# A change to a kernel

A Trainium2 kernel in Tile for eight cores. Each change is traced through the code before it is run; then its result is given, and at the end why.

## The inputs

From the reference program:

~~~python
D_MODEL = 2048
BATCH = 1
SEQ = 256
DEPTH = 1
CHUNK = 64
N_META = 16
CONV_WIDTH = D_MODEL // 2
CONV_GROUPS = 8
CONV_KERNEL = 31
HEAD_DIM = 128
N_DELTA_HEADS = (D_MODEL // 2) // HEAD_DIM
DELTA_WIDTH = N_DELTA_HEADS * HEAD_DIM
SHORT_CONV = 4
MIX_WIDTH = CONV_WIDTH + DELTA_WIDTH
N_GROUPS = 4
EXPERTS_PER_GROUP = 8
N_EXPERTS = N_GROUPS * EXPERTS_PER_GROUP
TOP_K = 2
D_EXPERT = 512
EPS = 1e-6
IN_COLS = 2 * CONV_WIDTH + 4 * DELTA_WIDTH + 2 * N_DELTA_HEADS
kernel_name = 'hybrid_conformer_deltanet_hmoe'
_drawn_inputs = setup_float32
def setup_float32(seed: int = 0) -> dict:
    key = jax.random.key(0)
    ks = jax.random.split(key, 24)
    f32 = jnp.float32
    def nrm(k, shape, scale):
        return jax.random.normal(k, shape, f32) * scale
    dt = jnp.exp(jax.random.uniform(ks[9], (DEPTH, N_DELTA_HEADS), f32, math.log(1e-3), math.log(1e-1)))
    return {
        'x': nrm(ks[0], (BATCH, SEQ, D_MODEL), 1.0),
        'meta': nrm(ks[1], (N_META, D_MODEL), 1.0),
        'attn_norm': 1.0 + nrm(ks[2], (DEPTH, D_MODEL), 0.02),
        'w_in': nrm(ks[3], (DEPTH, D_MODEL, IN_COLS), D_MODEL ** -0.5),
        'conv_dw_w': nrm(ks[4], (DEPTH, CONV_KERNEL, CONV_WIDTH), CONV_KERNEL ** -0.5),
        'conv_dw_b': nrm(ks[5], (DEPTH, CONV_WIDTH), 0.02),
        'conv_ln_g': 1.0 + nrm(ks[6], (DEPTH, CONV_WIDTH), 0.02),
        'conv_ln_b': nrm(ks[7], (DEPTH, CONV_WIDTH), 0.02),
        'short_conv_w': nrm(ks[8], (DEPTH, SHORT_CONV, 3 * DELTA_WIDTH), SHORT_CONV ** -0.5),
        'a_log': jnp.log(jax.random.uniform(ks[10], (DEPTH, N_DELTA_HEADS), f32, 1.0, 16.0)),
        'dt_bias': dt + jnp.log(-jnp.expm1(-dt)),
        'delta_norm_g': 1.0 + nrm(ks[11], (DEPTH, HEAD_DIM), 0.02),
        'w_out': nrm(ks[12], (DEPTH, MIX_WIDTH, D_MODEL), MIX_WIDTH ** -0.5),
        'ffn_norm': 1.0 + nrm(ks[13], (DEPTH, D_MODEL), 0.02),
        'w_group': nrm(ks[14], (DEPTH, D_MODEL, N_GROUPS), D_MODEL ** -0.5),
        'b_group': nrm(ks[15], (DEPTH, N_GROUPS), 0.01),
        'w_router': nrm(ks[16], (DEPTH, D_MODEL, N_EXPERTS), D_MODEL ** -0.5),
        'b_router': nrm(ks[17], (DEPTH, N_EXPERTS), 0.01),
        'w_gate': nrm(ks[18], (DEPTH, N_EXPERTS, D_MODEL, D_EXPERT), D_MODEL ** -0.5),
        'w_up': nrm(ks[19], (DEPTH, N_EXPERTS, D_MODEL, D_EXPERT), D_MODEL ** -0.5),
        'w_down': nrm(ks[20], (DEPTH, N_EXPERTS, D_EXPERT, D_MODEL), D_EXPERT ** -0.5),
        'final_norm': 1.0 + nrm(ks[21], (D_MODEL,), 0.02),
    }
def setup_float32(seed=0):
    import zlib
    import numpy as np
    out = dict(_drawn_inputs(seed))
    spreads = {}
    factors = {'attn_norm': 3.403,
     'conv_ln_g': 12.531,
     'conv_ln_b': 24.536,
     'delta_norm_g': 3.714,
     'ffn_norm': 2.875,
     'b_group': 177.141,
     'b_router': 5.294,
     'final_norm': 21.144,
     'conv_dw_b': 3.368}
    for name, (base, spread) in spreads.items():
        noise = np.random.default_rng([zlib.crc32(name.encode()), seed]).standard_normal(out[name].shape)
        drawn = base * np.exp(spread * noise) if base else spread * noise
        out[name] = jnp.asarray(drawn.astype(out[name].dtype))
    for name, factor in factors.items():
        out[name] = (out[name] * factor).astype(out[name].dtype)
    return out
def setup_inputs():
    return {k: jnp.asarray(v).astype(jnp.bfloat16) for k, v in setup_float32(0).items()}
~~~

## The kernel

This version passes the check below. Parts that the changes do not touch are left out, as marked.

~~~python
import numpy as np
import ml_dtypes
from concourse import mybir
import concourse.bass as bass
F32 = mybir.dt.float32
F16 = mybir.dt.float16
BF16 = mybir.dt.bfloat16
I32 = mybir.dt.int32
U32 = mybir.dt.uint32
ACT = mybir.ActivationFunctionType
ALU = mybir.AluOpType
AX = mybir.AxisListType
ALL8 = [list(range(8))]
S8 = ("core_a", "core_b", "hbm")
EPS = 1e-6
C = 128
NOSYNC = mybir.DependencyInfo(mybir.DependencyClass.NoSync, mybir.DependencyReason.DATA)
SYNC = mybir.DependencyInfo(mybir.DependencyClass.Sync, mybir.DependencyReason.DATA)
def input_shard_spec():
    return {
        "conv_dw_w": (None, None, S8),
        "conv_dw_b": (None, S8),
        "conv_ln_g": (None, S8),
        "conv_ln_b": (None, S8),
        "w_router": (None, S8, None),
        "w_group": (None, S8, None),
        "a_log": (None, S8),
        "dt_bias": (None, S8),
        "w_out": (None, None, S8),
    }
def kernel(tc, ins, outs):
# ... lines 32 to 36 left out
    pid_dve = nc.vector.partition_id()
    def bc(ap, shape):
        return ap.broadcast_to(shape)
    ptab = nc.inline_tensor((1.0 * np.arange(8)).astype(np.float32).reshape(8, 1), name="pidtab")
    cst = tc.alloc_tile_pool(name="cst", bufs=1)
    wpool = tc.alloc_tile_pool(name="wpool", bufs=7)
    late = tc.alloc_tile_pool(name="late", bufs=1)
    ptp = tc.alloc_tile_pool(name="ptp", bufs=2, space=bass.MemoryType.PSUM)
    pmm = tc.alloc_tile_pool(name="pmm", bufs=4, space=bass.MemoryType.PSUM)
    pbk = tc.alloc_tile_pool(name="pbk", bufs=2, space=bass.MemoryType.PSUM)
    mx = tc.alloc_tile_pool(name="mx", bufs=1)
    def ps(shape, dt=F32, name="mm"):
        return pmm.tile(shape, dt, tag="mm", name=name)
    def pst_(shape, dt=F32, name="tp"):
        return ptp.tile(shape, dt, tag="tp", name=name)
    def slot16(name):
        return wpool.tile([128, 8192], BF16, tag="ws", name=name)
# ... lines 54 to 66 left out
    R_AN, R_SC = 0, 16
    R_FN, R_CW, R_CB, R_LG, R_LB, R_NG, R_FS = 28, 44, 75, 76, 77, 78, 79
    NV = 81
    vecA = mx.tile([16, 128], BF16, name="vecA")
    vecS = mx.tile([12, 128], BF16, name="vecS")
    warm2 = mx.tile([128, 512], BF16, name="warm2")
    w2_ = v.memset(warm2[:], 0.0)
    vecB = mx.tile([53, 128], BF16, name="vecB")
# ... lines 75 to 81 left out
    wbd = mx.tile([128, 16, 16], BF16, name="wbd")
    with nc.allow_non_contiguous_dma(reason="gate columns"):
        sy.dma_start(out=wbd[:], in_=ins["w_in"][0, :, 6144:6160].rearrange("(j p) c -> p j c", p=128))
    adt = cst.tile([128, 2], BF16, name="adt")
    GA, GB, Q, K, V, Z = range(6)
    def load_seg(sg):
        sy.dma_start(out=win[sg],
                     in_=ins["w_in"][0, :, bass.ds(pid_sp * 128 + 1024 * sg, 128)].rearrange("(j p) c -> p j c", p=128))
# ... lines 90 to 103 left out
    pidf = cst.tile([128, 1], F32, name="pidf")
    sy.dma_start(out=pidf[:], in_=ptab[bass.ds(pid_sp, 1), 0].partition_broadcast(128))
    wo = late.tile([128, 16, 256], BF16, tag="b8a", name="wo")
# ... lines 107 to 109 left out
    xres = late.tile([128, 2, 256], BF16, name="xres")
    sy.dma_start(out=xres[:], in_=ins["x"][0, :, bass.ds(pid_sp * 256, 256)].rearrange("(b p) d -> p b d", p=128))
    wrb = late.tile([128, 2, 36], BF16, name="wrb")
    sy.dma_start(out=wrb[:, :, 0:4], in_=ins["w_group"][0].rearrange("(j p) c -> p j c", p=128))
    sy.dma_start(out=wrb[:, :, 4:36], in_=ins["w_router"][0].rearrange("(j p) c -> p j c", p=128))
    biasb = late.tile([128, 36], BF16, name="biasb")
# ... lines 116 to 118 left out
    def wload(out_, in_, after=None):
        d = sy.dma_start(out=out_, in_=in_)
        k = 3 if deep[0] else 2
        if len(chain) >= k:
            tc.add_manual_dep(d.ins, chain[-k], SYNC, reason="bounded prefetch")
        if chain:
            tc.add_manual_dep(d.ins, chain[-1], NOSYNC, reason="order")
        if after is not None:
            tc.add_manual_dep(d.ins, after, SYNC, reason="exchange first")
        chain.append(d.ins.name)
    def load_gu(name, e, after=[None] * 4):
        w = slot16(f"{name}{e}")[:].rearrange("p (j f) -> p j f", j=16)
        for h in range(4):
            wload(w[:, 4 * h:4 * h + 4, :],
                  ins[name][0, bass.ds(pid_sp + 8 * e, 1), 512 * h:512 * h + 512, :].rearrange("o (j p) f -> p (o j) f", p=128), after[h])
        return w
    def load_dn(n):
        w = slot16(f"wd{n}")[:].rearrange("p (e j f) -> p e j f", e=4, j=4)
        for e in range(4):
            wload(w[:, e], ins["w_down"][0, bass.ds(pid_sp + 8 * e, 1), :, 512 * n:512 * n + 512].rearrange("o (j p) f -> p (o j) f", p=128))
        return w
    WG, WU = [None] * 4, [None] * 4
    WG[0] = load_gu("w_gate", 0)
    WU[0] = load_gu("w_up", 0)
    WG[1] = load_gu("w_gate", 1)
    last_pe = [None]
    def inorder(r):
        if last_pe[0] is not None:
            tc.add_manual_dep(r.ins, last_pe[0], NOSYNC, reason="PE order")
        last_pe[0] = r.ins.name
        return r
    def mm(out_, lhsT, rhs, start=True, stop=True):
        return inorder(pe.matmul(out_, lhsT=lhsT, rhs=rhs, start=start, stop=stop))
    def tr(out_, in_, ident):
        return inorder(pe.transpose(out_, in_, ident))
    def psb(shape, dt=F32, name="bk"):
        return pbk.tile(shape, dt, tag="bk", name=name)
    onef = cst.tile([128, 128], F32, name="onef")
    g.memset(onef[:], 1.0)
    idf = cst.tile([128, 128], F32, name="idf")
    idb = cst.tile([128, 128], BF16, name="idb")
    id16 = cst.tile([128, 128], F16, name="id16")
    for t_ in (idb, idf, id16):
        g.affine_select(out=t_[:], in_=onef[:], pattern=[[-1, 128]], compare_op=ALU.is_equal, fill=0.0, base=0, channel_multiplier=1)
    upf = cst.tile([128, 128], F32, name="upf")
    g.affine_select(out=upf[:], in_=onef[:], pattern=[[1, 128]], compare_op=ALU.is_ge, fill=0.0, base=0, channel_multiplier=-1)
    zf = mx.tile([128, 128], F32, tag="zt", bufs=1, name="zf")
    g.memset(zf[:], 0.0)
    neg = mx.tile([128, 128], F32, name="neg")
    g.affine_select(out=neg[:], in_=zf[:], pattern=[[1, 128]], compare_op=ALU.is_ge, fill=-1e30, base=0, channel_multiplier=-1)
    pos = mx.tile([128, 128], F32, name="pos")
    g.affine_select(out=pos[:], in_=zf[:], pattern=[[-1, 128]], compare_op=ALU.is_ge, fill=1e30, base=-1, channel_multiplier=1)
    bd = {b: mx.tile([128, 128], F16, name=f"bd{b}") for b in (16, 32, 64)}
    sel_tmp = mx.tile([128, 128], F32, tag="zt", bufs=1, name="sel_tmp")
# ... lines 173 to 178 left out
    bdsu = mx.tile([128, 128], F32, name="bdsu")
# ... lines 180 to 182 left out
    DM = {}
    for b, hi, lo in ((32, bd[32], bd[16]), (64, bd[64], bd[32])):
        DM[b] = mx.tile([128, 128], F16, name=f"dm{b}")
        g.tensor_tensor(out=DM[b][:], in0=lo[:], in1=hi[:], op=ALU.subtract)
    DM[128] = mx.tile([128, 128], F16, name="dm128")
    g.tensor_scalar(out=DM[128][:], in0=bd[64][:], scalar1=-1.0, scalar2=None, op0=ALU.add)
    nbd16 = mx.tile([128, 128], F16, name="nbd16")
    g.tensor_scalar(out=nbd16[:], in0=bd[16][:], scalar1=-1.0, scalar2=None, op0=ALU.mult)
    onem = cst.tile([128, 128], F32, name="onem")
    v.memset(onem[:], 1.0 / 128.0)
    oneb = cst.tile([128, 128], BF16, name="oneb")
    v.memset(oneb[:], 1.0)
    epst = cst.tile([128, 3], F32, name="epst")
    for k_, e_ in enumerate((EPS, EPS * EPS * 128.0, 4 * EPS)):
        v.memset(epst[:, k_:k_ + 1], e_)
    mhalf = cst.tile([128, 3], F32, name="mhalf")
    v.memset(mhalf[:], -0.5)
    def rsq(dst, src, scale, eps, shape, nm, after=None):
        x = cst.tile(shape, F32, name=nm + "x")
        i_ = v.tensor_scalar(out=x[:], in0=src, scalar1=scale, scalar2=eps, op0=ALU.mult, op1=ALU.add)
        if after is not None:
            tc.add_manual_dep(i_.ins, after.ins.name, NOSYNC, reason="order")
        return g.tensor_tensor(out=dst, in0=x[:], in1=mhalf[:, 0:shape[1]], op=ALU.pow)
    def rsq_wide(dst, p, eps):
        k = [EPS, EPS * EPS * 128.0, 4 * EPS].index(eps)
        return s.activation(out=dst, in_=p, func=ACT.Abs_reciprocal_sqrt, bias=epst[:, k:k + 1])
# ... lines 209 to 211 left out
    NPE = 11
    T_PE = list(range(0, NPE))
    T_DV = list(range(NPE, 24))
    T_PO = list(range(24, 31))
    s.preload_act_table_set("natural_log_exp_and_others")
    ss = mx.tile([128, 3], F32, name="ss")
# ... lines 218 to 221 left out
    tc.add_manual_dep(r0_.ins, w2_.ins.name, NOSYNC, reason="order")
    r1_ = s.activation(out=junk[:, 1, :], in_=xt[:, 1, :], func=ACT.Square, accum_out=ss[:, 2:3])
    vc = cst.tile([128, NV], F32, name="vc")
# ... lines 225 to 237 left out
        for jj in range(nj):
# ... lines 239 to 244 left out
    for j in range(16):
        if j in (7, 9, 11, 13, 15):
            prev_ = r1_ if j == 7 else last_uh
            last_uh = s.activation(out=uh[:, j, :], in_=pts[j], func=ACT.Copy, scale=vc[:, j:j + 1])
            tc.add_manual_dep(last_uh.ins, prev_.ins.name, NOSYNC, reason="order")
        else:
            prev_ = last_uv
            last_uv = v.tensor_scalar(out=uh[:, j, :], in0=pts[j], scalar1=vc[:, j:j + 1], scalar2=None, op0=ALU.mult)
            tc.add_manual_dep(last_uv.ins, prev_.ins.name, NOSYNC, reason="order")
    pvS_ = s.activation(out=vc[:, 16:28], in_=pvS[:], func=ACT.Copy)
    tc.add_manual_dep(pvS_.ins, last_uh.ins.name, NOSYNC, reason="order")
    rc = mx.tile([128, 3], F32, name="rc")
    rc_ = rsq(rc[:], ss[:], 1.0 / 2048, EPS, [128, 3], "r1", last_uv)
    for k in (4, 5, 6, 7, 8, 9, 10, 11, 0, 1, 2, 3):
        d_ = g.tensor_scalar(out=dsc[:, k, :], in0=idb[:], scalar1=vc[:, R_SC + k:R_SC + k + 1], scalar2=None, op0=ALU.mult)
        tc.add_manual_dep(d_.ins, rc_.ins.name, NOSYNC, reason="order")
    dr = mx.tile([128, 272], F32, tag="w1", bufs=1, name="dr")
# ... lines 262 to 264 left out
    OFF = [0, 16, 144]
# ... lines 266 to 272 left out
    def inproj(sg, two, p):
        for j in range(16):
            yield lambda j=j: mm(p[:], win[sg][:, j, :], uh[:, j, :], start=(j == 0), stop=(j == 15 and not two))
    def inproj_lo(sg, p):
        for j in range(16):
            yield lambda j=j: mm(p[:], win[sg][:, j, :], ul[:, j, :], start=False, stop=(j == 15))
    def run(it):
        for f in it:
            f()
# ... lines 282 to 298 left out
    bg = mx.tile([128, 3, 16], F32, name="bg")
    v.tensor_tensor(out=bg[:], in0=pbd[:], in1=bc(rc[:].unsqueeze(2), [128, 3, 16]), op=ALU.mult)
    adf = mx.tile([128, 2], F32, name="adf")
    tc.add_manual_dep(v.tensor_copy(adf[:], adt[:]).ins, last_dr.ins.name, NOSYNC, reason="order")
    bdt = mx.tile([128, 2, 3], F32, name="bdt")
    v.tensor_copy(bdt[:, 1, :], bg[:, :, bass.ds(pid_dve + 8, 1)].rearrange("p b c -> p (b c)"))
    v.tensor_scalar(out=bdt[:, 0, :], in0=bg[:, :, bass.ds(pid_dve, 1)].rearrange("p b c -> p (b c)"), scalar1=-80.0, scalar2=None, op0=ALU.max)
    m16 = mx.tile([128, 1], F32, name="m16")
    g.tensor_copy(m16[:], bd[16][:, 0:1])
    nega = mx.tile([128, 1], F32, name="nega")
    tc.add_manual_dep(s.activation(out=nega[:], in_=adf[:, 0:1], func=ACT.Exp).ins, last_uh.ins.name, NOSYNC, reason="order")
    t1 = mx.tile([128, 3], F32, name="t1")
    s.activation(out=t1[:], in_=bdt[:, 1, :], func=ACT.Abs, bias=adf[:, 1:2])
    t2 = mx.tile([128, 3], F32, name="t2")
    s.activation(out=t2[:], in_=t1[:], func=ACT.Exp, scale=-1.0)
    beta = mx.tile([128, 3], F32, name="beta")
    s.activation(out=beta[:], in_=bdt[:, 0, :], func=ACT.Exp, scale=-1.0)
    t3 = mx.tile([128, 3], F32, name="t3")
    ln_ = s.activation(out=t3[:], in_=t2[:], func=ACT.Ln, bias=1.0)
    def preload(name, after):
        i_ = s.preload_act_table_set(name)
        tc.add_manual_dep(i_.ins, after.ins.name, NOSYNC, reason="order")
        return i_
    preload("exp_and_others", ln_)
    gl = mx.tile([128, 3], F32, name="gl")
# ... lines 324 to 330 left out
    def short_pp(p, qi):
        pp = mx.tile([128, 275], F16, name=f"pp{qi}")
        g.memset(pp[:, 0:3], 0.0)
        v.tensor_tensor(out=pp[:, 3:275], in0=p[:], in1=rB[:], op=ALU.mult)
        return pp
    def short_conv(c, pp, qi):
        for k in range(4):
            yield lambda k=k: mm(c[:], dsc[:, 4 * qi + k, :], pp[:, k:k + 272], start=(k == 0), stop=(k == 3))
    def short_silu(c, qi):
        if qi != 1:
            y = mx.tile([128, 272], F16, name=f"y{qi}")
            s.activation(out=y[:], in_=c[:], func=ACT.Silu)
            return y
        th = mx.tile([128, 272], F32, tag="th", bufs=2, name=f"th{qi}")
        s.activation(out=th[:], in_=c[:], func=ACT.Tanh, scale=0.5)
        y = mx.tile([128, 272], F16, name=f"y{qi}")
        v.scalar_tensor_tensor(out=y[:], in0=th[:], scalar=1.0, in1=c[:], op0=ALU.add, op1=ALU.mult)
        return y
    res = {}
    UL = [12, 13, 14, 15] + list(range(12))
    def ul_part(j0, j1):
        for j in UL[j0:j1]:
            u_ = v.scalar_tensor_tensor(out=ul[:, j, :], in0=pts[j], scalar=vc[:, j:j + 1], in1=uh[:, j, :], op0=ALU.mult, op1=ALU.subtract)
            tc.add_manual_dep(u_.ins, last_uv.ins.name, SYNC, reason="order")
    def bulk_gen():
# ... lines 356 to 360 left out
        bB = mx.tile([128, 272], F32, name="bB")
# ... lines 362 to 364 left out
        aB = mx.tile([128, 272], F32, tag="w1", bufs=1, name="aB")
# ... lines 366 to 369 left out
        yhi = mx.tile([128, 286], BF16, name="yhi")
        ylo = mx.tile([128, 286], BF16, name="ylo")
        s.activation(out=yhi[:], in_=y32[:], func=ACT.Copy)
        g.tensor_tensor(out=ylo[:], in0=y32[:], in1=yhi[:], op=ALU.subtract)
        cb2 = mx.tile([128, 1], F32, name="cb2")
        v.tensor_scalar(out=cb2[:], in0=vc[:, R_CB:R_CB + 1], scalar1=2.0, scalar2=None, op0=ALU.mult)
        accD = mx.tile([128, 256], F32, name="accD")
        accP = mx.tile([128, 256], F32, name="accP")
        for i, k in enumerate(T_PO):
# ... lines 379 to 381 left out
            else:
                tmpP = mx.tile([128, 256], F32, tag="tmpP", bufs=2, name=f"tmpP{k}")
# ... lines 384 to 402 left out
        cv = mx.tile([128, 256], F32, tag="g1", bufs=4, name="cv")
# ... lines 404 to 410 left out
        cvc = mx.tile([128, 256], F32, tag="g1", bufs=4, name="cvc")
        v.tensor_tensor(out=cvc[:], in0=cv[:], in1=pmu[:], op=ALU.subtract)
        cs = mx.tile([128, 256], F32, tag="g1", bufs=4, name="cs")
# ... lines 414 to 423 left out
        zr = mx.tile([128, 256], F32, name="zr")
        v.tensor_tensor(out=zr[:], in0=pZ_[:, 16:272], in1=rB[:, 16:272], op=ALU.mult)
        zg = mx.tile([128, 256], F32, name="zg")
        s.activation(out=zg[:], in_=zr[:], func=ACT.Silu)
        res.update(zg=zg, cvc=cvc, pvr=pvr)
    def dv_taps(a, b):
        for i in range(a, b):
            k = T_DV[i]
            w = vc[:, R_CW + k:R_CW + k + 1]
            if i == 0:
                v.tensor_scalar(out=res["accD"][:], in0=res["y32"][:, k:k + 256], scalar1=w, scalar2=res["cb2"][:], op0=ALU.mult, op1=ALU.add)
            else:
                v.scalar_tensor_tensor(out=res["accD"][:], in0=res["y32"][:, k:k + 256], scalar=w, in1=res["accD"][:], op0=ALU.mult, op1=ALU.add)
    bulk = bulk_gen()
    def fill(n):
        for _ in range(n):
            f = next(bulk, None)
            if f is None:
                return
            f()
    pgc = pst_([128, 3], name="pgc")
    mm(pgc[:], upf[:], gl[:])
    gc = mx.tile([128, 3], F32, name="gc")
# ... lines 447 to 456 left out
    sqk = mx.tile([128, 272], BF16, name="sqk")
# ... lines 458 to 468 left out
    df = mx.tile([128, 3, 128], F32, tag="ua", bufs=1, name="df")
    v.tensor_tensor(out=df[:], in0=pgb[:], in1=bc(gc[:].unsqueeze(2), [128, 3, 128]), op=ALU.subtract)
    decT = xD[:, 0:384].rearrange("p (b c) -> p b c", b=3)
    decS = mx.tile([128, 3, 128], F32, name="decS")
    v.tensor_tensor(out=decS[:], in0=df[:], in1=bc(pos[:].unsqueeze(1), [128, 3, 128]), op=ALU.max)
    exps = [s.activation(out=decS[:], in_=decS[:], func=ACT.Exp, scale=-1.0)]
    kss = mx.tile([128, 3], F32, name="kss")
    v.tensor_scalar(out=kss[:], in0=pss[:], scalar1=4 * EPS, scalar2=None, op0=ALU.add)
    kr = mx.tile([128, 3], F32, name="kr")
    g.tensor_tensor(out=kr[:], in0=kss[:], in1=mhalf[:], op=ALU.pow)
    br2 = mx.tile([128, 3], F32, name="br2")
# ... lines 480 to 484 left out
    exps.append(s.activation(out=decT[:], in_=decT[:], func=ACT.Exp))
    egB = xD[:, 384:768].rearrange("p (b c) -> p b c", b=3)
    exps.append(s.activation(out=egB[:], in_=pgb[:], func=ACT.Exp))
    egc = mx.tile([128, 3], F32, name="egc")
    exps.append(s.activation(out=egc[:], in_=gc[:], func=ACT.Exp))
    kdc = mx.tile([128, 3], F32, name="kdc")
    kdc_ = s.activation(out=kdc[:], in_=df[:, :, 127], func=ACT.Exp)
    ld_ = preload("silu_and_others", kdc_)
    for x_ in exps:
        tc.add_manual_dep(ld_.ins, x_.ins.name, NOSYNC, reason="order")
    bgc = mx.tile([128, 3], F32, name="bgc")
    g.tensor_tensor(out=bgc[:], in0=br2[:], in1=egc[:], op=ALU.mult)
    hbeta = mx.tile([128, 3], F32, name="hbeta")
    g.tensor_tensor(out=hbeta[:], in0=beta[:], in1=kr[:], op=ALU.mult)
    DSm = {}
    for b in (32, 64, 128):
        DSm[b] = mx.tile([128, 2, 128], F16, name=f"DSm{b}")
# ... lines 502 to 504 left out
    P = mx.tile([128, 3, 128], F16, tag="P", bufs=3, name="P0")
# ... lines 506 to 510 left out
    Qm = mx.tile([128, 3, 128], F16, tag="Q", bufs=3, name="Q0")
    v.tensor_copy(Qm[:], pQT[:])
    Gs = mx.tile([128, 2, 128], F16, name="Gs")
    for b in range(2):
        s.activation(out=Gs[:, b], in_=pG[:, 1 + b, :], func=ACT.Copy, scale=br2[:, 1 + b:2 + b])
    E = {}
    for b in (32, 64, 128):
        E[b] = mx.tile([128, 2, 128], F16, name=f"E{b}")
# ... lines 519 to 522 left out
    kbg = mx.tile([128, 3, 128], F16, name="kbg")
    kd = mx.tile([128, 2, 128], F16, name="kd")
# ... lines 525 to 531 left out
    X = mx.tile([128, 3, 128], F16, tag="X", bufs=2, name="X1")
    v.tensor_tensor(out=X[:], in0=P[:], in1=idB, op=ALU.add)
    Zt = mx.tile([128, 3, 128], F16, tag="Z", bufs=2, name="Z1")
    v.tensor_tensor(out=Zt[:], in0=Qm[:], in1=idB, op=ALU.add)
    def mmn(p, lhs, rhs, n):
        for b in range(n):
            mm(p[:, b, :], lhs[:, b, :], rhs[:, b, :])
    def acc2(name, base, lhs, rhs, n):
        p = ps([128, n, 128], name=name)
        for b in range(n):
            mm(p[:, b, :], id16[:], base[:, b, :], start=True, stop=False)
            mm(p[:, b, :], lhs[:, b, :], rhs[:, b, :], start=False, stop=True)
        return p
    def upd(name, base, lhs, rhs, n):
        p = ps([128, n, 128], name=name)
        for b in range(n):
            mm(p[:, b, :], id16[:], base[:, b, :], start=True, stop=False)
            mm(p[:, b, :], lhs[:, b, :], rhs[:, b, :], start=False, stop=True)
        return p
    def square(st, P, Qm):
        pP = ps([128, 3, 128], name=f"pP{st}")
        mmn(pP, Qm, P, 3)
        pQ = ps([128, 3, 128], name=f"pQ{st}")
        mmn(pQ, P, Qm, 3)
        P2 = mx.tile([128, 3, 128], F16, tag="P", bufs=3, name=f"P{st + 1}")
        s.activation(out=P2[:], in_=pP[:], func=ACT.Copy)
        Q2 = mx.tile([128, 3, 128], F16, tag="Q", bufs=3, name=f"Q{st + 1}")
        v.tensor_copy(Q2[:], pQ[:])
        return P2, Q2
    def update(st, X, Zt, P, Qm):
        pX = upd(f"pX{st}", X, Qm, X, 3)
        X2 = mx.tile([128, 3, 128], F16, tag="X", bufs=2, name=f"X{st + 2}")
        v.tensor_copy(X2[:], pX[:])
        pZ = upd(f"pZ{st}", Zt, P, Zt, 3)
        Z2 = mx.tile([128, 3, 128], F16, tag="Z", bufs=2, name=f"Z{st + 2}")
        s.activation(out=Z2[:], in_=pZ[:], func=ACT.Copy)
        return X2, Z2
# ... lines 569 to 571 left out
    X, Zt = update(0, X, Zt, Pa, Qa)
    fill(2)
    Pc, Qc = square(2, Pb, Qb)
    X, Zt = update(1, X, Zt, Pb, Qb)
    fill(2)
    X, Zt = update(2, X, Zt, Pc, Qc)
    fill(8)
    ZM = Zt
    vn = mx.tile([128, 3, 128], F16, name="vn")
    vb = mx.tile([128, 3, 128], F16, name="vb")
    S = [None] * 2
    def meta_state():
# ... lines 584 to 595 left out
        S[0] = mx.tile([128, 128], F16, name="S0")
        s.activation(out=S[0][:], in_=pS0[:], func=ACT.Copy)
    X = X[:, 1:3, :]
    Zt = Zt[:, 1:3, :]
    for i, b in enumerate((32, 64, 128)):
        pp_ = ps([128, 2, 128], name=f"pp{b}")
        mmn(pp_, E[b], Zt, 2)
        Pp = mx.tile([128, 2, 128], F16, tag="Pp", bufs=2, name=f"Pp{b}")
# ... lines 604 to 610 left out
        Zn = mx.tile([128, 2, 128], F16, tag="Zn", bufs=2, name=f"Zn{b}")
        v.tensor_copy(Zn[:], pz[:])
        if b != 128:
# ... lines 614 to 616 left out
            Xn = mx.tile([128, 2, 128], F16, tag="Xn", bufs=2, name=f"Xn{b}")
            s.activation(out=Xn[:], in_=px[:], func=ACT.Copy)
            X = Xn[:]
# ... lines 620 to 628 left out
    ZT = [ZM[:, 0, :], Zt[:, 0, :], Zt[:, 1, :]]
# ... lines 630 to 632 left out
    nwT = mx.tile([128, 2, 128], F16, name="nwT")
# ... lines 634 to 638 left out
    intraT = mx.tile([128, 2, 128], F16, name="intraT")
    v.tensor_tensor(out=intraT[:], in0=pqk[:], in1=decT[:, 1:3, :], op=ALU.mult)
    qdT = mx.tile([128, 2, 128], F16, name="qdT")
    g.tensor_tensor(out=qdT[:], in0=yq[:, 16:272].rearrange("p (b t) -> p b t", b=2), in1=egB[:, 1:3, :], op=ALU.mult)
    qsq = mx.tile([128, 256], BF16, name="qsq")
    s.activation(out=qsq[:], in_=yq[:, 16:272], func=ACT.Square, scale=float(np.sqrt(128.0 * EPS)))
    fill(3)
    for b in (1, 2):
# ... lines 647 to 651 left out
        if b == 1:
            pst1 = ps([128, 128], name="pS1")
            mm(pst1[:], kd[:, 1, :], vn[:, 1, :])
            S[1] = mx.tile([128, 128], F16, name="S1")
# ... lines 656 to 662 left out
    def conv_tail():
        cvc, pvr = res["cvc"], res["pvr"]
        cr = mx.tile([128, 256], F32, tag="g1", bufs=4, name="cr")
        rsq_wide(cr[:], pvr[:], 4 * EPS)
        v.tensor_tensor(out=cvc[:], in0=cvc[:], in1=cr[:], op=ALU.mult)
        m32 = mx.tile([128, 256], F32, tag="g1", bufs=4, name="m32")
        s.activation(out=m32[:], in_=cvc[:], func=ACT.Silu, scale=vc[:, R_LG:R_LG + 1], bias=vc[:, R_LB:R_LB + 1])
        v.tensor_copy(mixc[:, 0, :], m32[:])
        v.tensor_tensor(out=mixc[:, 1, :], in0=m32[:], in1=mixc[:, 0, :], op=ALU.subtract)
        return cc.remote_dma_broadcast_einops(ec[:], mixc[:], remote_sem=sem_c, repeat="R p c t -> S p R c t")
    mixd = late.tile([128, 256], F16, name="mixd")
    mixc = late.tile([128, 2, 256], BF16, name="mixc")
    ed = late.tile([128, 8, 256], F16, tag="b4", name="ed")
    ec = late.tile([128, 8, 2, 256], BF16, tag="b8b", name="ec")
    e2 = late.tile([128, 2, 8, 256], BF16, name="e2")
    el = late.tile([128, 8, 74], F32, name="el")
# ... lines 679 to 684 left out
    osq = mx.tile([128, 256], BF16, name="osq")
# ... lines 686 to 689 left out
    of = mx.tile([128, 256], F32, name="of")
    v.scalar_tensor_tensor(out=of[:], in0=pof, scalar=vc[:, R_NG:R_NG + 1], in1=zg[:], op0=ALU.mult, op1=ALU.mult)
    orr = mx.tile([128, 256], F32, name="orr")
    rsq_wide(orr[:], pms[:], EPS * EPS * 128.0)
    last_mix = v.tensor_tensor(out=mixd[:], in0=of[:], in1=orr[:], op=ALU.mult)
    nd = cc.remote_dma_broadcast_einops(ed[:], mixd[:], remote_sem=sem_d, repeat="R p t -> S p R t")
    for i_ in range(14):
# ... lines 697 to 703 left out
    pmm = tc.alloc_tile_pool(name="pm2", bufs=6, space=bass.MemoryType.PSUM)
    mo = tc.alloc_tile_pool(name="mo", bufs=1)
# ... lines 706 to 715 left out
    h2 = late.tile([128, 2, 256], F32, name="h2")
    for b in range(2):
        v.tensor_tensor(out=h2[:, b, :], in0=ph[b][:], in1=xres[:, b, :], op=ALU.add)
    wrf = late.tile([128, 2, 36], F32, name="wrf")
    for j in range(2):
        w_ = v.tensor_scalar(out=wrf[:, j, :], in0=wrb[:, j, :], scalar1=vc[:, R_FS + j:R_FS + j + 1], scalar2=None, op0=ALU.mult)
        tc.add_manual_dep(w_.ins, last_mix.ins.name, NOSYNC, reason="DVE order")
# ... lines 723 to 726 left out
    h2T = mo.tile([128, 2, 2, 128], F32, tag="jt", name="h2T")
    v.tensor_copy(h2T[:, 0], ph2[:, 0])
    s.activation(out=h2T[:, 1], in_=ph2[:, 1], func=ACT.Copy)
    lgp = late.tile([128, 2, 37], F32, name="lgp")
    jk = mo.tile([128, 2, 256], F32, name="jk")
# ... lines 732 to 739 left out
    h2b = late.tile([128, 2, 256], BF16, name="h2b")
    preload("abs_reciprocal_sqrt_and_small", s.activation(out=h2b[:], in_=h2[:], func=ACT.Copy))
    nh = cc.remote_dma_broadcast_einops(e2[:], h2b[:], remote_sem=sem_h, repeat="R p c t -> S p c R t")
    cc.wait_inc(sem_l, nl, acquire=[el[:]])
    cc.wait_inc(sem_h, nh, acquire=[e2[:]])
    col.__exit__(None, None, None)
    WU[1] = load_gu("w_up", 1)
    WG[2] = load_gu("w_gate", 2, [ph_first, None, None, None])
    lg = mo.tile([128, 2, 37], F32, name="lg")
    lg_ = v.tensor_reduce(out=lg[:].rearrange("p b c -> p (b c)"), in_=el[:].rearrange("p r c -> p c r"), axis=AX.X, op=ALU.add)
    after = lg_.ins.name
    WU[2] = load_gu("w_up", 2, [None, after, None, None])
    deep[0] = True
    WG[3] = load_gu("w_gate", 3)
    for i_ in range(10):
        wp = pst_([128, 512], name="wp3")
        w_ = mm(wp[:], oneb[:], wo[:, 0:2, :])
        if i_ == 0:
            tc.add_manual_dep(w_.ins, lg_.ins.name, SYNC, reason="order")
    r2 = mo.tile([128, 2], F32, name="r2")
    preload("exp_and_others", s.activation(out=r2[:], in_=lg[:, :, 36], func=ACT.Abs_reciprocal_sqrt, scale=1.0 / 2048, bias=epst[:, 0:1]))
    lo = mo.tile([128, 2, 36], F32, name="lo")
    for b in range(2):
        v.scalar_tensor_tensor(out=lo[:, b, :], in0=lg[:, b, 0:36], scalar=r2[:, b:b + 1], in1=biasb[:], op0=ALU.mult, op1=ALU.add)
    gm = mo.tile([128, 2], F32, name="gm")
    v.tensor_reduce(out=gm[:], in_=lo[:, :, 0:4], axis=AX.X, op=ALU.max)
    pen = mo.tile([128, 2, 4], F32, name="pen")
    for b in range(2):
        pen_ = v.tensor_scalar(out=pen[:, b], in0=lo[:, b, 0:4], scalar1=gm[:, b:b + 1], scalar2=-1e30, op0=ALU.is_lt, op1=ALU.mult)
    gd = mo.tile([128, 2, 4], F32, name="gd")
    gd_ = v.tensor_tensor(out=gd[:], in0=lo[:, :, 0:4], in1=bc(gm[:].unsqueeze(2), [128, 2, 4]), op=ALU.subtract)
    ge = mo.tile([128, 2, 4], F32, name="ge")
    s.activation(out=ge[:], in_=gd[:], func=ACT.Exp)
    le = mo.tile([128, 2, 4, 8], F32, name="le")
    tc.add_manual_dep(gd_.ins, pen_.ins.name, NOSYNC, reason="order")
    v.tensor_tensor(out=le[:], in0=lo[:, :, 4:36].rearrange("p b (g e) -> p b g e", g=4), in1=bc(pen[:].unsqueeze(3), [128, 2, 4, 8]), op=ALU.add)
    top = mo.tile([128, 2, 8], F32, name="top")
    idx = mo.tile([128, 2, 8], U32, name="idx")
# ... lines 778 to 780 left out
    iot4 = mo.tile([128, 4], F32, name="iot4")
    g.iota(iot4[:], pattern=[[8, 4]], base=0, channel_multiplier=0, allow_small_or_imprecise_dtypes=True)
    g.tensor_scalar(out=iot4[:], in0=iot4[:], scalar1=pidf[:], scalar2=None, op0=ALU.add)
    iotC = mo.tile([128, C], F32, name="iotC")
    g.iota(iotC[:], pattern=[[1, C]], base=1, channel_multiplier=0, allow_small_or_imprecise_dtypes=True)
    upb = mo.tile([128, 128], BF16, name="upb")
    g.tensor_copy(upb[:], upf[:])
    oh = mo.tile([128, 2, 2, 4], F32, name="oh")
    v.tensor_tensor(out=oh[:], in0=bc(idx[:, :, 0:2].unsqueeze(3), [128, 2, 2, 4]),
                    in1=bc(iot4[:].unsqueeze(1).unsqueeze(1), [128, 2, 2, 4]), op=ALU.is_equal)
    an = mo.tile([128, 2], BF16, name="an")
    with nc.allow_low_precision(reason="counts 0 and 1 are exact"):
        v.tensor_reduce(out=an[:], in_=oh[:].rearrange("p b k e -> p b (k e)"), axis=AX.X, op=ALU.add)
    anb = an
    pr = ps([128, 2], name="pr")
    pe.matmul(pr[:, 0:1], lhsT=upb[:], rhs=anb[:, 0:1], start=True, stop=True)
    pe.matmul(pr[:, 1:2], lhsT=oneb[:], rhs=anb[:, 0:1], start=True, stop=False)
    pe.matmul(pr[:, 1:2], lhsT=upb[:], rhs=anb[:, 1:2], start=False, stop=True)
    slot = mo.tile([128, 2], F32, name="slot")
    sl_ = v.tensor_tensor(out=slot[:], in0=pr[:], in1=an[:], op=ALU.mult)
    sel = mo.tile([128, 2, C], F16, name="sel")
    for b in range(2):
        se_ = v.tensor_scalar(out=sel[:, b], in0=iotC[:], scalar1=slot[:, b:b + 1], scalar2=r2[:, b:b + 1], op0=ALU.is_equal, op1=ALU.mult)
    pg = mo.tile([128, 2], F32, name="pg")
    tc.add_manual_dep(v.tensor_reduce(out=pg[:], in_=ge[:], axis=AX.X, op=ALU.add).ins, se_.ins.name, NOSYNC, reason="order")
    v.reciprocal(pg[:], pg[:])
    w12 = mo.tile([128, 2, 2], F32, name="w12")
    dv = mo.tile([128, 2], F32, name="dv")
    tc.add_manual_dep(v.tensor_tensor(out=dv[:], in0=top[:, :, 1], in1=top[:, :, 0], op=ALU.subtract).ins, se_.ins.name, NOSYNC, reason="order")
    ev = mo.tile([128, 2], F32, name="ev")
    preload("silu_and_others", s.activation(out=ev[:], in_=dv[:], func=ACT.Exp))
    v.tensor_scalar(out=dv[:], in0=ev[:], scalar1=1.0, scalar2=None, op0=ALU.add)
    v.reciprocal(dv[:], dv[:])
    v.tensor_tensor(out=w12[:, :, 0], in0=dv[:], in1=pg[:], op=ALU.mult)
    v.tensor_tensor(out=w12[:, :, 1], in0=w12[:, :, 0], in1=ev[:], op=ALU.mult)
    ow = mo.tile([128, 2, 2, 4], F32, name="ow")
    v.tensor_tensor(out=ow[:].rearrange("p b k e -> p (b k) e"), in0=oh[:].rearrange("p b k e -> p (b k) e"),
                    in1=bc(w12[:].rearrange("p b k -> p (b k)").unsqueeze(2), [128, 4, 4]), op=ALU.mult)
    wt = mo.tile([128, 2, 4], F16, name="wt")
    v.tensor_tensor(out=wt[:], in0=ow[:, :, 0, :], in1=ow[:, :, 1, :], op=ALU.add)
    sel01 = mo.tile([128, 2, C], F16, name="sel01")
    for b in range(2):
        v.tensor_scalar(out=sel01[:, b], in0=iotC[:], scalar1=slot[:, b:b + 1], scalar2=None, op0=ALU.is_equal)
    e2f = e2[:].rearrange("p b r t -> p b (r t)")
    ug = mo.tile([128, 16, C], F16, name="ug")
    for q in range(4):
        pgt = ps([128, 4, C], name=f"pgt{q}")
        for jj in range(4):
            j = 4 * q + jj
            for b in range(2):
                pe_last = pe.matmul(pgt[:, jj, :], lhsT=e2f[:, b, 128 * j:128 * j + 128], rhs=sel[:, b], start=(b == 0), stop=(b == 1))
        for jj in range(4):
            j = 4 * q + jj
            gcol = vc[:, R_FN + j:R_FN + j + 1]
            if j % 2:
                s.activation(out=ug[:, j, :], in_=pgt[:, jj, :], func=ACT.Copy, scale=gcol)
            else:
                v.tensor_scalar(out=ug[:, j, :], in0=pgt[:, jj, :], scalar1=gcol, scalar2=None, op0=ALU.mult)
    e2own = mo.tile([128, 4, 2, 64], BF16, name="e2own")
    v.tensor_copy(e2own[:].rearrange("p n b c -> p b n c"),
                  e2f.rearrange("p b (n c) -> p b n c", n=4)[:, :, :, bass.ds(pid_dve * 64, 64)])
    pm_ = ps([128, 4], name="pm_")
    for b in range(2):
        pe.matmul(pm_[:], lhsT=sel01[:, b], rhs=wt[:, b, :], start=(b == 0), stop=(b == 1))
    msl = mo.tile([128, 4], F32, name="msl")
    s.activation(out=msl[:], in_=pm_[:], func=ACT.Copy)
    selT = mo.tile([128, 2, 128], F16, name="selT")
    pst = ptp.tile([128, 2, 128], F16, tag="tp", name="pst")
    for b in range(2):
        pe.transpose(pst[:, b, :], sel01[:, b], id16[:])
    s.activation(out=selT[:], in_=pst[:], func=ACT.Copy)
    hidT = mo.tile([128, 4, 4, C], F16, name="hidT")
    rin = mo.tile([128, 4, 8, 2, 64], BF16, name="rin")
    fa = mo.tile([128, 4, 8, 66], F32, name="fa")
    col2 = tc.collective(replica_groups=ALL8, shared_outs=[rin[:], fa[:]], sems=8, stream="out")
    c2 = col2.__enter__()
    WD = []
    def turn(e, hid):
        pt_ = ptp.tile([128, 4, C], F16, tag="tp", name=f"pht{e}")
        for f in range(4):
            mm_ = pe.transpose(pt_[:, f, :], hid[:, 128 * f:128 * f + 128], id16[:])
        s.activation(out=hidT[:, e, 0:2], in_=pt_[:, 0:2], func=ACT.Copy)
        v.tensor_copy(hidT[:, e, 2:4], pt_[:, 2:4])
    hids = []
    for e in range(4):
        wg, wu = WG[e], WU[e]
        pgg = ps([128, 512], name=f"pgg{e}")
        for j in range(16):
            pe.matmul(pgg[:], lhsT=ug[:, j, :], rhs=wg[:, j, :], start=(j == 0), stop=(j == 15))
        if e == 0:
            WU[3] = load_gu("w_up", 3)
        te = mo.tile([128, 512], F32, tag="te", bufs=2, name=f"te{e}")
        te_ = s.activation(out=te[:], in_=pgg[:], func=ACT.Silu)
        if e == 3:
            preload("abs_reciprocal_sqrt_and_small", te_)
        if e:
            turn(e - 1, hids[e - 1])
        pu_ = ps([128, 512], name=f"puu{e}")
        for j in range(16):
            pe.matmul(pu_[:], lhsT=ug[:, j, :], rhs=wu[:, j, :], start=(j == 0), stop=(j == 15))
        if e < 2:
            WD.append(load_dn(len(WD)))
            if e == 1:
                WD.append(load_dn(len(WD)))
        elif e == 2:
            WD.append(load_dn(len(WD)))
        hid = mo.tile([128, 512], F16, tag="hid", bufs=2, name=f"hid{e}")
        v.scalar_tensor_tensor(out=hid[:], in0=pu_[:], scalar=msl[:, e:e + 1], in1=te[:], op0=ALU.mult, op1=ALU.mult)
        hids.append(hid)
    gown = mo.tile([128, 4, 64], BF16, name="gown")
    with nc.allow_non_contiguous_dma(reason="own columns"):
        for n in range(4):
            gl_ = sy.dma_start(out=gown[:, n, :], in_=ins["final_norm"][bass.ds(pid_sp * 64 + 512 * n, 64)].partition_broadcast(128))
            tc.add_manual_dep(gl_.ins, after, SYNC, reason="exchange first")
    fo = late.tile([128, 2, 4, 8, 64], BF16, tag="b8a", name="fo")
    sent = {}
    def rs_piece(n):
        c2.wait_inc(c2.sems[n], sent[n], acquire=[rin[:, n]])
        prr = ps([128, 128], name=f"prr{n}")
        for r in range(8):
            pe.matmul(prr[:], lhsT=idb[:], rhs=rin[:, n, r].rearrange("p b d -> p (b d)"), start=(r == 0), stop=False)
        pe.matmul(prr[:], lhsT=idb[:], rhs=e2own[:, n].rearrange("p b d -> p (b d)"), start=False, stop=True)
        h3f = mo.tile([128, 66], F32, tag="h3", bufs=2, name=f"h3{n}")
        h3 = h3f[:, 0:64].bitcast(BF16)
        pv = prr[:].rearrange("p (b d) -> p b d", b=2)
        hs = h3f[:, 64:66]
        v.tensor_tensor(out=h3.rearrange("p (b d) -> p b d", b=2), in0=pv, in1=bc(gown[:, n].unsqueeze(1), [128, 2, 64]), op=ALU.mult)
        for b in range(2):
            s.activation(out=jf[:, b], in_=pv[:, b], func=ACT.Square, accum_out=hs[:, b:b + 1])
        sent[4 + n] = c2.remote_dma_broadcast_einops(fa[:, n], h3f[:], remote_sem=c2.sems[4 + n], repeat="R p d -> S p R d")
    jf = mo.tile([128, 2, 64], F32, name="jf")
    for n in range(4):
        wd = WD[n]
        py = ps([128, 512], name=f"py{n}")
        for e in range(4):
            if n == 0 and e == 3:
                turn(3, hids[3])
            for f in range(4):
                pe.matmul(py[:], lhsT=hidT[:, e, f, :], rhs=wd[:, e, f, :], start=(e == 0 and f == 0), stop=(e == 3 and f == 3))
        y = mo.tile([128, 512], F16, tag="y", bufs=2, name=f"y{n}")
        s.activation(out=y[:], in_=py[:], func=ACT.Copy)
        acc = mo.tile([128, 2, 512], BF16, tag="acc", bufs=2, name=f"acc{n}")
        for b in range(2):
            pa = ps([128, 512], name=f"pa{b}{n}")
            pe.matmul(pa[:], lhsT=selT[:, b, :], rhs=y[:], start=True, stop=True)
            if b:
                s.activation(out=acc[:, b], in_=pa[:], func=ACT.Copy)
            else:
                v.tensor_copy(acc[:, b], pa[:])
        sent[n] = c2.remote_dma_broadcast_einops(rin[:, n], acc[:], remote_sem=c2.sems[n], rearrange="R p b (S d) -> S p R b d", sizes={"S": 8})
        if n >= 1:
            rs_piece(n - 1)
# ... lines 933 to 936 left out
    fsum = mo.tile([128, 2], F32, name="fsum")
    v.tensor_reduce(out=fsum[:], in_=fa[:, :, :, 64:66].rearrange("p n r b -> p b n r"), axis=AX.XY, op=ALU.add)
    rf = mo.tile([128, 2], F32, name="rf")
# ... lines 940 to 954 left out
~~~

## The check

Each version is built for the chip and then run in the instruction-level simulator with its race detector on. The run must end, and the outputs must be finite and agree with the reference within bounds. A version can fail by a data race, a semaphore race, a deadlock, NaN or inf, wrong values, a read of memory that it has not written, or a refusal by the build. The simulator fills memory that was never written with NaN and refuses most reads of bytes that still belong to an earlier tile. Tile gives a tile its slot at its first write; tiles of one tag take their slots in the order in which the code first writes them, while other ready work may be reordered; a deadlock over slots is found when the kernel is built.

## Change 1, to the kernel above

~~~diff
--- before.py
+++ after.py
@@ -14,6 +14,7 @@
 S8 = ("core_a", "core_b", "hbm")
 EPS = 1e-6
 C = 128
+W = 64
 NOSYNC = mybir.DependencyInfo(mybir.DependencyClass.NoSync, mybir.DependencyReason.DATA)
 SYNC = mybir.DependencyInfo(mybir.DependencyClass.Sync, mybir.DependencyReason.DATA)
 def input_shard_spec():
@@ -751,7 +752,7 @@
     WU[2] = load_gu("w_up", 2, [None, after, None, None])
     deep[0] = True
     WG[3] = load_gu("w_gate", 3)
-    for i_ in range(10):
+    for i_ in range(5):
         wp = pst_([128, 512], name="wp3")
         w_ = mm(wp[:], oneb[:], wo[:, 0:2, :])
         if i_ == 0:
@@ -788,19 +789,35 @@
     oh = mo.tile([128, 2, 2, 4], F32, name="oh")
     v.tensor_tensor(out=oh[:], in0=bc(idx[:, :, 0:2].unsqueeze(3), [128, 2, 2, 4]),
                     in1=bc(iot4[:].unsqueeze(1).unsqueeze(1), [128, 2, 2, 4]), op=ALU.is_equal)
-    an = mo.tile([128, 2], BF16, name="an")
-    with nc.allow_low_precision(reason="counts 0 and 1 are exact"):
-        v.tensor_reduce(out=an[:], in_=oh[:].rearrange("p b k e -> p b (k e)"), axis=AX.X, op=ALU.add)
-    anb = an
-    pr = ps([128, 2], name="pr")
-    pe.matmul(pr[:, 0:1], lhsT=upb[:], rhs=anb[:, 0:1], start=True, stop=True)
-    pe.matmul(pr[:, 1:2], lhsT=oneb[:], rhs=anb[:, 0:1], start=True, stop=False)
-    pe.matmul(pr[:, 1:2], lhsT=upb[:], rhs=anb[:, 1:2], start=False, stop=True)
+    mk = mo.tile([128, 2, 4], BF16, name="mk")
+    v.tensor_tensor(out=mk[:], in0=oh[:, :, 0], in1=oh[:, :, 1], op=ALU.add)
+    pr = ps([128, 2, 4], name="pr")
+    pc = ps([128, 2, 4], name="pc")
+    mm(pr[:, 0, :], upb[:], mk[:, 0, :], start=True, stop=False)
+    mm(pr[:, 1, :], upb[:], mk[:, 1, :], start=False, stop=False)
+    mm(pr[:, 1, :], oneb[:], mk[:, 0, :], start=False, stop=False)
+    for e in range(3):
+        for b in range(2):
+            mm(pr[:, :, e + 1:4], oneb[:], bc(mk[:, b, e:e + 1].unsqueeze(1), [128, 2, 3 - e]), start=False, stop=(e == 2 and b == 1))
+    for b in range(2):
+        mm(pc[:, 1, :], oneb[:], mk[:, b, :], start=(b == 0), stop=False)
+    for e in range(3):
+        for b in range(2):
+            mm(pc[:, 0, e + 1:4], oneb[:], bc(mk[:, b, e:e + 1], [128, 3 - e]), start=False, stop=(e == 2 and b == 1))
+    slot4 = mo.tile([128, 2, 4], F32, name="slot4")
+    v.tensor_tensor(out=slot4[:], in0=pr[:], in1=mk[:], op=ALU.mult)
     slot = mo.tile([128, 2], F32, name="slot")
-    sl_ = v.tensor_tensor(out=slot[:], in0=pr[:], in1=an[:], op=ALU.mult)
+    v.tensor_reduce(out=slot[:], in_=slot4[:], axis=AX.X, op=ALU.add)
     sel = mo.tile([128, 2, C], F16, name="sel")
     for b in range(2):
         se_ = v.tensor_scalar(out=sel[:, b], in0=iotC[:], scalar1=slot[:, b:b + 1], scalar2=r2[:, b:b + 1], op0=ALU.is_equal, op1=ALU.mult)
+    cnt = mo.tile([1, 2, 4], I32, name="cnt")
+    cn_ = v.tensor_scalar(out=cnt[:], in0=pc[0:1], scalar1=float(C), scalar2=None, op0=ALU.min)
+    tc.add_manual_dep(cn_.ins, se_.ins.name, NOSYNC, reason="order")
+    v.memset(cnt[:, 0, 0:1], 0)
+    ET = mybir.EngineType
+    first = [nc.values_load(cnt[0:1, 0, e:e + 1], engines=[ET.DVE], min_val=0, max_val=C) for e in range(4)]
+    many = [nc.values_load(cnt[0:1, 1, e:e + 1], engines=[ET.DVE, ET.PE, ET.Activation], min_val=0, max_val=C) for e in range(4)]
     pg = mo.tile([128, 2], F32, name="pg")
     tc.add_manual_dep(v.tensor_reduce(out=pg[:], in_=ge[:], axis=AX.X, op=ALU.add).ins, se_.ins.name, NOSYNC, reason="order")
     v.reciprocal(pg[:], pg[:])
@@ -822,7 +839,13 @@
     for b in range(2):
         v.tensor_scalar(out=sel01[:, b], in0=iotC[:], scalar1=slot[:, b:b + 1], scalar2=None, op0=ALU.is_equal)
     e2f = e2[:].rearrange("p b r t -> p b (r t)")
-    ug = mo.tile([128, 16, C], F16, name="ug")
+    ug = mo.tile([128, 16, 2 * C], F16, name="ug")
+    zz_ = g.memset(ug[:, :, C:2 * C], 0.0)
+    wB = mo.tile([128, 4, 2 * C], F16, name="wB")
+    g.memset(wB[:, :, C:2 * C], 0.0)
+    hidT = mo.tile([128, 4, 4, 2 * C], F16, name="hidT")
+    hz_ = v.memset(hidT[:].rearrange("p e f c -> p (e f c)"), 0.0)
+    tc.add_manual_dep(hz_.ins, last_mix.ins.name, NOSYNC, reason="order")
     for q in range(4):
         pgt = ps([128, 4, C], name=f"pgt{q}")
         for jj in range(4):
@@ -833,60 +856,52 @@
             j = 4 * q + jj
             gcol = vc[:, R_FN + j:R_FN + j + 1]
             if j % 2:
-                s.activation(out=ug[:, j, :], in_=pgt[:, jj, :], func=ACT.Copy, scale=gcol)
+                s.activation(out=ug[:, j, 0:C], in_=pgt[:, jj, :], func=ACT.Copy, scale=gcol)
             else:
-                v.tensor_scalar(out=ug[:, j, :], in0=pgt[:, jj, :], scalar1=gcol, scalar2=None, op0=ALU.mult)
+                v.tensor_scalar(out=ug[:, j, 0:C], in0=pgt[:, jj, :], scalar1=gcol, scalar2=None, op0=ALU.mult)
     e2own = mo.tile([128, 4, 2, 64], BF16, name="e2own")
     v.tensor_copy(e2own[:].rearrange("p n b c -> p b n c"),
                   e2f.rearrange("p b (n c) -> p b n c", n=4)[:, :, :, bass.ds(pid_dve * 64, 64)])
-    pm_ = ps([128, 4], name="pm_")
-    for b in range(2):
-        pe.matmul(pm_[:], lhsT=sel01[:, b], rhs=wt[:, b, :], start=(b == 0), stop=(b == 1))
-    msl = mo.tile([128, 4], F32, name="msl")
-    s.activation(out=msl[:], in_=pm_[:], func=ACT.Copy)
+    pwb = ps([128, 4, C], name="pwb")
+    for e in range(4):
+        for b in range(2):
+            mm(pwb[:, e, :], bc(wt[:, b, e:e + 1], [128, 128]), sel01[:, b], start=(b == 0), stop=(b == 1))
+    s.activation(out=wB[:, :, 0:C], in_=pwb[:], func=ACT.Copy)
     selT = mo.tile([128, 2, 128], F16, name="selT")
     pst = ptp.tile([128, 2, 128], F16, tag="tp", name="pst")
     for b in range(2):
         pe.transpose(pst[:, b, :], sel01[:, b], id16[:])
     s.activation(out=selT[:], in_=pst[:], func=ACT.Copy)
-    hidT = mo.tile([128, 4, 4, C], F16, name="hidT")
-    rin = mo.tile([128, 4, 8, 2, 64], BF16, name="rin")
+    rin = late.tile([128, 4, 8, 2, 64], BF16, tag="b8b", name="rin")
     fa = mo.tile([128, 4, 8, 66], F32, name="fa")
     col2 = tc.collective(replica_groups=ALL8, shared_outs=[rin[:], fa[:]], sems=8, stream="out")
     c2 = col2.__enter__()
     WD = []
-    def turn(e, hid):
-        pt_ = ptp.tile([128, 4, C], F16, tag="tp", name=f"pht{e}")
-        for f in range(4):
-            mm_ = pe.transpose(pt_[:, f, :], hid[:, 128 * f:128 * f + 128], id16[:])
-        s.activation(out=hidT[:, e, 0:2], in_=pt_[:, 0:2], func=ACT.Copy)
-        v.tensor_copy(hidT[:, e, 2:4], pt_[:, 2:4])
-    hids = []
+    def window(e, k):
+        off = first[e] + W * k
+        uw = mo.tile([128, 16, W], F16, tag="uw", bufs=2, name=f"uw{e}{k}")
+        v.tensor_copy(uw[:], ug[:, :, bass.ds(off, W)])
+        pgu = [ps([128, 4, W], name=f"pg{q}{e}{k}") for q in range(2)]
+        for q, w in ((0, WG[e]), (1, WU[e])):
+            for f in range(4):
+                for j in range(16):
+                    pe.matmul(pgu[q][:, f, :], lhsT=w[:, j, 128 * f:128 * f + 128], rhs=uw[:, j, :], start=(j == 0), stop=(j == 15))
+        te = mo.tile([128, 4, W], F32, tag="te", bufs=2, name=f"te{e}{k}")
+        te_ = s.activation(out=te[:], in_=pgu[0][:], func=ACT.Silu)
+        v.tensor_tensor(out=te[:], in0=te[:], in1=bc(wB[:, e, bass.ds(off, W)].unsqueeze(1), [128, 4, W]), op=ALU.mult)
+        v.tensor_tensor(out=hidT[:, e, :, bass.ds(off, W)], in0=te[:], in1=pgu[1][:], op=ALU.mult)
+        return te_
     for e in range(4):
-        wg, wu = WG[e], WU[e]
-        pgg = ps([128, 512], name=f"pgg{e}")
-        for j in range(16):
-            pe.matmul(pgg[:], lhsT=ug[:, j, :], rhs=wg[:, j, :], start=(j == 0), stop=(j == 15))
+        te_ = window(e, 0)
+        with tc.If(many[e] > W):
+            window(e, 1)
         if e == 0:
             WU[3] = load_gu("w_up", 3)
-        te = mo.tile([128, 512], F32, tag="te", bufs=2, name=f"te{e}")
-        te_ = s.activation(out=te[:], in_=pgg[:], func=ACT.Silu)
-        if e == 3:
-            preload("abs_reciprocal_sqrt_and_small", te_)
-        if e:
-            turn(e - 1, hids[e - 1])
-        pu_ = ps([128, 512], name=f"puu{e}")
-        for j in range(16):
-            pe.matmul(pu_[:], lhsT=ug[:, j, :], rhs=wu[:, j, :], start=(j == 0), stop=(j == 15))
-        if e < 2:
+        if e < 3:
             WD.append(load_dn(len(WD)))
-            if e == 1:
-                WD.append(load_dn(len(WD)))
-        elif e == 2:
+        if e == 1:
             WD.append(load_dn(len(WD)))
-        hid = mo.tile([128, 512], F16, tag="hid", bufs=2, name=f"hid{e}")
-        v.scalar_tensor_tensor(out=hid[:], in0=pu_[:], scalar=msl[:, e:e + 1], in1=te[:], op0=ALU.mult, op1=ALU.mult)
-        hids.append(hid)
+    s.preload_act_table_set("abs_reciprocal_sqrt_and_small")
     gown = mo.tile([128, 4, 64], BF16, name="gown")
     with nc.allow_non_contiguous_dma(reason="own columns"):
         for n in range(4):
@@ -913,10 +928,8 @@
         wd = WD[n]
         py = ps([128, 512], name=f"py{n}")
         for e in range(4):
-            if n == 0 and e == 3:
-                turn(3, hids[3])
             for f in range(4):
-                pe.matmul(py[:], lhsT=hidT[:, e, f, :], rhs=wd[:, e, f, :], start=(e == 0 and f == 0), stop=(e == 3 and f == 3))
+                pe.matmul(py[:], lhsT=hidT[:, e, f, 0:C], rhs=wd[:, e, f, :], start=(e == 0 and f == 0), stop=(e == 3 and f == 3))
         y = mo.tile([128, 512], F16, tag="y", bufs=2, name=f"y{n}")
         s.activation(out=y[:], in_=py[:], func=ACT.Copy)
         acc = mo.tile([128, 2, 512], BF16, tag="acc", bufs=2, name=f"acc{n}")
~~~

### Trace

1. Hunks in order.
 - `W = 64` is a new constant.
 - The dummy `wp3` loop drops from 10 to 5 trips (tag "tp").
 - Routing: `an` goes; the PSUM tile `pr` grows from [128,2] to [128,2,4]; `mk` [128,2,4], the PSUM tile `pc` [128,2,4] (tag "mm"), `slot4`, `cnt` I32 [1,2,4] and the register lists `first` and `many` come in.
 - `ug` doubles to 2C columns; `wB` is new; `hidT` doubles and moves up. Zero memsets are added.
 - `msl` and `pm_` give way to `pwb` and `wB`.
 - `rin` moves to `late`, tag "b8b". `turn` goes.
 - `window(e, k)` replaces the expert body, with `tc.If(many[e] > W)`. The `load_dn` calls are regrouped and the table preload loses its edge.
 - `py` reads `hidT[..., 0:C]`.

2. `wp3`: the SYNC edge on trip 0 remains and nothing reads `wp`. Five trips only shorten the warm-up. Closed.

3. Can one token carry two of this core's experts, so that summing `slot4` over e mixes two ranks? `iot4` is pid + {0,8,16,24}, one expert per group. `pen` puts -1e30 on every group but the best, so both top choices lie in one group. A row of `mk` has at most one 1, and the reduce over e picks one rank. Closed by `scalar2=-1e30`.

4. `pr` accumulation. The first `mm` writes `pr[:, 0, :]` with start, clearing the bank's bits. The second writes `pr[:, 1, :]` without start: bits clear, so it overwrites. The third adds `oneb` times `mk[:, 0]` there.
 For e=0, `pr[:, :, 1:4]` gains the totals of expert 0 from b=0 and b=1; e=1 adds to columns 2:4; e=2 to column 3. All eight columns are written before any add to them. The Trainium skill's PSUM page states this per-column overwrite-or-add rule. The chain is kept in order by `inorder`. The result is a 1-based packed slot, matching `iotC` with base=1. Closed.

5. `pc` accumulation, by the same walk. `mm(pc[:, 1, :], ..., start=(b == 0))` clears the bank's bits and writes columns (1,0) to (1,3); b=1 adds. Then `pc[:, 0, e + 1:4]`: e=0 writes (0,1),(0,2),(0,3); e=1 adds to (0,2),(0,3); e=2 adds to (0,3). The smallest index reached is e+1 = 1. Column (0,0) is written by no instruction.

6. Who reads (0,0)? `cn_ = v.tensor_scalar(out=cnt[:], in0=pc[0:1], ...)` takes partition 0 of the whole tile, 8 columns, including (0,0). Does the start flag on row 1 put a zero there? No: the PSUM page says `first_mm` clears bits over the zero region, not data, and bytes of the region that the matmul does not write keep their old contents. So (0,0) holds either the NaN fill or an earlier tile's bytes. The bank lies in pool `pm2`, allocated late over PSUM that earlier pools used, so old tile bytes are likely.

7. Does `v.memset(cnt[:, 0, 0:1], 0)` close it? It stands after `cn_`, and Tile keeps the write-after-write order. It repairs the value in `cnt`, so `first[0]` is 0 and no wrong number follows. The read of four unwritten PSUM bytes has still taken place, and the check counts such a read as a failure on its own. No printed line writes that column or narrows the operand. This is a fault on every schedule and every core.

8. `cnt` values otherwise: row 0 holds the start of each expert, row 1 the count, clipped to 128. Row 1 has no gap. DVE may read PSUM and write int32 SBUF. `first` is loaded on DVE, the only engine that uses it in a slice; `many` on DVE, PE and Activation, the three engines inside the If.

9. Window bounds: off = `first[e]` + 64k, at most 128 + 64 = 192; plus W it is 256 = 2C. `ug`, `wB` and `hidT` all have 256 columns. The tails C:2C of `ug` and `wB` are zeroed on GpSimd, in SBUF, legal; columns 0:C come from `pgt` and `pwb`. `hidT` is wholly zeroed. Closed.

10. Does one window damage another expert's `hidT`? It is indexed by e, and `wB[:, e]` is zero at slots owned by other experts, since `wt` is zero for those tokens. If `many` is 65 or more, k=1 covers the remainder up to 128. Untouched columns stay zero from `hz_`. Closed.

11. PSUM in `window`: `pgu[q]` is 4*64*4 = 1024 bytes, one bank. Four groups start and end one after another, so each start clears bits but leaves finished data. `pwb` is 4*128*4 = 2048 bytes, exactly a bank, likewise sequential. The stationary operand with step 0 lies within the column steps given. The last multiply has one SBUF and one PSUM input. Closed.

12. Weight slots, tag "ws" with 7 bufs: WG0, WU0, WG1, WU1, WG2, WU2, WG3 fill them. After e=0, WU3 takes WG0's slot and WD0 takes WU0's, both after the If that last reads them. After e=1, WD1 and WD2 take WG1's and WU1's; after e=2, WD3 takes WG2's. Four WD loads in all, and no wait points forward. No deadlock.

13. `rin` in "b8b" has 4*8*2*64*2 = 8192 bytes, as has `ec`. Can a peer write `rin` while this core still reads `ec`? A peer sends `acc` only after the routing exchange, which needs this core's `el` and `e2`, and those derive from `h2`. The lines that read `ec` are left out; the data chain suggests order. SBUF in `mo` grows about 2 KiB net; the total cannot be formed.

14. The late preload `s.preload_act_table_set(...)` has no edge to the last Silu. Code order puts it after the fourth If, which is scheduled as one unit. Whether it could move before it is not shown; this is at most a possible fault, met later.

15. Ranking. The read of `pc[0,0,0]` is met first, before any window, and is certain. The preload order and the If's handling are only possible. Forecast: the simulator objects to a read of PSUM bytes that this tile never wrote. The remaining doubt is whether that read is excused because its result is overwritten.

Verdict before the run: it reads memory that it has not written, or goes out of bounds (chance of passing: 13 in 100).

### Result

The version read memory that it had not written, or went out of bounds.

~~~text
concourse.bass_interp.WorkerFailure: Worker process crashed during simulation: 1 (exit code 1), 2 (exit code 1), 3 (exit code 1), 4 (exit code 1), 5 (exit code 1), 6 (exit code 1), 7 (exit code 1), 8 (exit code 1)
Worker 1 raised RuntimeError: Attempt to read data for psum tensor pc_1220 (id: 102) accessed memory that's potentially conflicting with
- pms_1024 (line 50, id: 77)
(The other workers' errors are in this exception's `raised`, and on stderr.)
~~~

## Trying a fix

Steps 5 to 7 found it. The message's `pc_1220` is `pc`; its conflict `pms_1024` is the earlier tile whose bytes show through the unwritten column (0,0). The repair narrows the read to columns 1 to 7; a later memset cannot excuse it.

~~~diff
--- before.py
+++ after.py
@@ -813,5 +813,5 @@
         se_ = v.tensor_scalar(out=sel[:, b], in0=iotC[:], scalar1=slot[:, b:b + 1], scalar2=r2[:, b:b + 1], op0=ALU.is_equal, op1=ALU.mult)
     cnt = mo.tile([1, 2, 4], I32, name="cnt")
-    cn_ = v.tensor_scalar(out=cnt[:], in0=pc[0:1], scalar1=float(C), scalar2=None, op0=ALU.min)
+    cn_ = v.tensor_scalar(out=cnt[:].rearrange("p k e -> p (k e)")[:, 1:8], in0=pc[0:1].rearrange("p k e -> p (k e)")[:, 1:8], scalar1=float(C), scalar2=None, op0=ALU.min)
     tc.add_manual_dep(cn_.ins, se_.ins.name, NOSYNC, reason="order")
     v.memset(cnt[:, 0, 0:1], 0)
~~~

Columns 1 to 7 of `pc` are all written by its matmuls, and the existing memset supplies the eighth word of `cnt`, so every register load reads written bytes. The patch takes no space and adds no instruction. The crash hid everything later: the four `tc.If` units, `rin` in the slot of `ec`, and the table preload without an edge. None of these is shown to fail, but they carry the remaining doubt. Chance of passing: 75 in 100.

The patched version passed the check.

The run confirms that the read of column (0,0) was the only thing this check objected to; it says nothing of a chip, on which the patched version was not run. The unwritten column is no longer an operand, and the memset alone supplies `cnt[0,0,0]`. The program computes the same values as before the patch, so the patch only quiets the check. Narrowing was not the only repair: writing column (0,0) before the read would also have met the rule. The patch gives up no part of the change. The late table preload passed.

## Why change 1 failed

The rule that decides is on the Trainium skill's PSUM page: a start flag clears the bits of a bank, not its data, so a column that no matmul names keeps the bytes of whatever held the bank before. Before the change, `pr[:, 0:1]` and `pr[:, 1:2]` were both written ahead of the read that formed `slot`, and `pc` did not exist.

By the code only the checker objects: the stale value reaches `cnt[0,0,0]` alone, and the memset replaces it before the `values_load` calls. On a chip not run.

The trace in hindsight. Steps 5, 6 and 7 decided the case and hold. Recounted: seven of eight columns written, four bytes unwritten, `mo` growth of 2048 bytes apart from small tiles, four `load_dn` calls. The result settles step 6's doubt in favour of an earlier tile's bytes, and step 15's: a read whose result is overwritten is not excused. Step 13 rested on left-out readers of `ec`, step 14 on unseen scheduling. The patched version keeps both the `b8b` `rin` and the preload without an edge, so neither fails this check; the chip is not settled by that.

To carry over. When matmuls fill a PSUM tile by column ranges, list the columns written and compare them with the span of each read. A start flag does not zero the unwritten ones, and a later overwrite of the result does not excuse the read in this simulator.
